# A change to a kernel

A Trainium2 kernel in raw Bass. Each change is traced through the code before it is run; then its result is given, and at the end why.

## The inputs

From the reference program:

~~~python
D_MODEL = 1024
BATCH = 1
SEQ = 256
DEPTH = 1
GRID_W = 64
CTX_LEN = 256
FNET_DIM = 512
FNET_GROUPS = 4
FNET_GROUP_DIM = FNET_DIM // FNET_GROUPS
HG_DIM = 512
HG_HEADS = 4
HG_HEAD_DIM = HG_DIM // HG_HEADS
HG_CHUNK = 16
D_FF = 2816
CONV_K = 3
N_MOD = 6
EPS = 1e-6
OFF_FNET = 0
OFF_Q = OFF_FNET + FNET_DIM
OFF_FF = OFF_Q + HG_DIM
OFF_FB = OFF_FF + HG_DIM
OFF_I = OFF_FB + HG_DIM
OFF_G = OFF_I + HG_DIM
OFF_GA = OFF_G + HG_DIM
OFF_GB = OFF_GA + D_MODEL
IN_DIM = OFF_GB + D_MODEL
CHUNK = 64
N_PREV_CHUNKS = 8
BAND = N_PREV_CHUNKS + 1
D_MIX = D_MODEL
HEAD_DIM = 64
ATTN_WIDTH = D_MIX // 2
N_ATTN_HEADS = ATTN_WIDTH // HEAD_DIM
CONV_WIDTH = D_MIX // 4
POOL_WIDTH = D_MIX - ATTN_WIDTH - CONV_WIDTH
POOL_WINDOWS = (2, 4, 8, 16)
N_POOL_GROUPS = len(POOL_WINDOWS)
POOL_GROUP = POOL_WIDTH // N_POOL_GROUPS
REL_CLIP = 128
D_IN = 3 * ATTN_WIDTH + 3 * CONV_WIDTH + POOL_WIDTH
D_FF_2 = 4 * D_MODEL
NEG_INF = -1e30
_drawn_inputs = setup_inputs
def setup_inputs(seed=0):
    out = dict(first_inputs(seed))
    for name, value in second_inputs(seed + 1).items():
        if name != "x":
            out[name + "_2"] = value
    return out
def setup_inputs(seed=0):
    import zlib
    import numpy as np
    out = dict(_drawn_inputs(seed))
    spreads = {}
    factors = {'ctx': 8.0,
     'c_ctx': 8.0,
     'hg_lb': 8.0,
     'hg_onorm_g': 4.155,
     'ffn_conv_b': 7.899,
     'q_norm_g_2': 8.0,
     'k_norm_g_2': 8.0,
     'rel_bias_2': 6.403}
    for name, (base, spread) in spreads.items():
        noise = np.random.default_rng([zlib.crc32(name.encode()), seed]).standard_normal(out[name].shape)
        drawn = base * np.exp(spread * noise) if base else spread * noise
        out[name] = jnp.asarray(drawn.astype(out[name].dtype))
    for name, factor in factors.items():
        out[name] = (out[name] * factor).astype(out[name].dtype)
    return out
~~~

## The kernel

This version passes the check below. Parts that the changes do not touch are left out, as marked.

~~~python
import numpy as np
import concourse.bass as bass
from concourse import mybir
F32 = mybir.dt.float32
F32R = mybir.dt.float32r
U8 = mybir.dt.uint8
ALU = mybir.AluOpType
ACT = mybir.ActivationFunctionType
AX = mybir.AxisListType
P = 128
T = 256
D = 1024
KT = D // P
# ... lines 14 to 36 left out
def chunk_plan():
# ... lines 38 to 47 left out
    for i in range(22):
        plan.append(("ffn_up", i, 2048))
# ... lines 50 to 62 left out
def weight_tables():
    plan = chunk_plan()
    place = {(name, i): n for n, (name, i, _) in enumerate(plan)}
    split = [(name, i) for name, i, _ in plan if name not in ("ada_p", "ada_hi")]
    turn = {key: q for q, key in enumerate(split)}
    by_pool, by_dve, both = [], [], []
# ... lines 69 to 76 left out
                 if by[q]] for q in range(len(split))]
    return plan, place, split, turn, by_pool, by_dve, both, lo_marks
def product_tables(split):
    ends, groups, claimed, emptied = {}, 0, {}, []
    for name, i in split:
        n = {"w_a": 2, "w_b": 2}.get(name, 1)
        if name == "w_in" and 2 <= i < 8 or (name, i) in (("w_out", 3), ("w_out_2", 3)):
            n = 2
        if (name, i) in (("ffn_down", 10), ("w_mlp2", 15)):
            n = 4
        groups += n
        ends[name, i] = groups
        if name == "w_in":
            e = ([("q_done", i + 1)] if i < 2 else [("f_sig", 2 * i - 3), ("f_sig", 2 * i - 2)] if i < 6 else
                 [("v_done", 2 * i - 11), ("v_done", 2 * i - 10)] if i < 8 else [("fu_done", i - 7)] if i < 10 else
                 [("sg_done", i - 9)] if i < 12 else [("ga_done", i - 11)] if i < 16 else [("gb_done", i - 15)])
        elif name in ("w_a", "w_b"):
            e = [(f"gate_{name[2]}", 2 * i + 1), (f"gate_{name[2]}", 2 * i + 2)]
        elif name in ("w_out", "w_out_2"):
            x = "x1" if name == "w_out" else "x3"
            e = [(x, 2 * i + 2)] if i < 3 else [(x, 7), (x, 8)]
        elif name == "ffn_up":
            e = [("conv", 16 * i + 16)]
        elif name == "w_in_2":
            e = [("proj", i + 1)] if i < 4 else [("val_2", 2 * i - 6)] if i < 6 else [("proj", i - 1)]
        elif name == "w_mlp1":
            e = [("relu", i + 1)]
        else:
            e = []
        claimed[name, i] = len(emptied)
        emptied += e
    return ends, claimed, emptied
MISC = [(f"c{n}", "c_silu", n + 1) for n in range(4)]
MISC += [("ada0", "shift_row", 1), ("colx", "rms_in", 1), ("ada1", "shift_row", 2), ("mod0", "mod", 3),
         ("mod1", "mod", 6), ("ada2", "shift_row", 3), ("ada3", "shift_row", 4), ("mod2", "mod", 9),
         ("mod3", "mod", 12), ("colc", "rms_in", 2), ("rowc", "h1_mul", 16)]
MISC += [(f"ctx_t{n}", "ktt", n + 1) for n in range(4)] + [(f"diag{n}", "diag_out", n + 1) for n in range(2)]
MISC += [(f"lev{n}", "lev_out", n + 1) for n in range(4)] + [(f"state{n}", "st_done", n + 1) for n in range(2)]
MISC += [(f"lev{n}", "lev_out", n + 1) for n in (4, 5)] + [(f"dft1{n}", "t1_done", 2 * n + 2) for n in range(2)]
MISC += [(f"lev{n}", "lev_out", n + 1) for n in range(6, 14)]
MISC += [(f"dft2{n}", "yf_fold", 2 * n + 2) for n in range(2)] + [(f"wide{n}", "wide_out", n + 1) for n in range(2)]
MISC += [(f"out{n}", "on_done", n + 1) for n in range(2)] + [("rdo_col", "rdo_rms", 1)]
MISC += [(f"rdo_row{n}", "rdo_gain", 2 * n + 2) for n in range(2)] + [("col1", "rms_x", 1)]
MISC2 = [("rows2", "rr_done", 2), ("qkc0", "qk_rms", 1), ("qkc1", "qk_rms", 2), ("qkc2", "qk_rms", 3),
         ("kn0", "k_norm", 1), ("qkc3", "qk_rms", 4), ("kn1", "k_norm", 2)]
MISC2 += [(f"sc{n}", "score", (4, 6, 8, 12, 14, 16)[n]) for n in range(6)]
MISC2 += [(f"pt{n}", "pt_done", n + 1) for n in range(6)] + [("pool", "pool_out", 2)]
MISC2 += [(f"av{n}", "mix_lo", n + 3) for n in range(2)] + [("col3", "rms_x", 2), ("rows3", "rr_done", 3)]
def misc_tables():
    where, before = {}, {}
    last = {}
    for n, (name, sem, value) in enumerate(MISC, 1):
        b = 3 + n % 5
        where[name], before[name] = b, last.get(b)
# ... lines 131 to 137 stand in the diff
        where[name], before[name] = b, last[b]
        last[b] = (sem, value)
    return where, before, acc1, [last[b] for b in (4, 5, 6, 7)]
SEMS = """vec_in c_in cctx_in ident_in x_in ctx_in raw0 raw1 raw2 raw3 ada_s0 ada_s1 ada_s2 ada_s3 ada_p0 ada_p1 ada_p2 stores
ones_set c2_silu lb_step lb_exp c_spread c_silu ada_dot ada_col shift_row shift_t mod sq_in sum_x sum_c col_in
rms_in rstd_in row_in h1_mul h1_hi h1_lo w_hi lo_pool lo_dve gemm q_done masks_set f_sig f_gate v_done xs_edge
one_minus scan k_ctx qf ks ctx_t ktt diag diag_out k_merged lev lev_out kf bp state_mm st_done dft1 t1_done
t1_mirror dft2 yf_even yf_fold yf_hi yf_lo wide wide_out o_mm on_done on_sq rdo_col rdo_rms rdo_rstd rdo_row
rdo_gain rdo_norm yh_hi yh_lo fu_done sg_done ga_done gb_done gate_a gate_b merged mg_hi mg_lo side mods x1 sq1
sq1_sum h2_mul h2_hi h2_lo mid conv silu gate a_hi a_lo x2 h3_hi sq2 h3_lo col2 rstd2 rms2 rr_done proj qk_sq qk_col
qk_rms qk_rstd k_row k_norm val_2 score_mm score row_max exp exp_rstd prob pt_mm pt_done x_norm pool_step pool_mm
pool_out conv_2 mix_hi mix_lo av x3 sq3 h4_hi h4_lo sq3_sum relu square f_hi f_lo tables_in late_in col_x rms_x
rstd_x row_x""".split()
def build(nc, io):
    s = {n: nc.alloc_semaphore(n) for n in SEMS}
    plan, place, split, turn, by_pool, by_dve, both, lo_marks = weight_tables()
    ends, claimed, emptied = product_tables(split)
    misc_bank, misc_free, acc1_free, acc2_free = misc_tables()
    starts = {split[q]: (ends[split[q - 1]] if q else 0) for q in range(len(split))}
    start = 16512
    cursor = [start]
    def put(name, shape, dt, offset):
        return nc.alloc_sbuf_tensor_at(name, shape, dt, offset=offset)
    def keep(name, shape, dt=F32):
        size = int(np.prod(shape[1:])) * (1 if dt == U8 else 4)
        t = put(name, shape, dt, cursor[0])
        cursor[0] += (size + 31) // 32 * 32
        return t
    raw = [keep(f"raw{i}", [P, CH]) for i in range(NRAW)]
    whi = [keep(f"whi{i}", [P, CH], F32R) for i in range(NHI)]
    wlo = [keep(f"wlo{i}", [P, CH], F32R) for i in range(NHI)]
    XR = keep("XR", [P, KT, T])
    con = keep("con", [P, NC])
    masks = keep("masks", [P, len(LEVELS), P], U8)
    vec = keep("vec", [P, NV])
    CB = keep("CB", [P, D])
    RC = keep("RC", [P, 64])
    ones = keep("ones", [P, T])
    eps = keep("eps", [P, 1])
    C2 = keep("C2", [P, KT, 2])
    MOD = keep("MOD", [P, 16, 2])
    warmed = keep("warmed", [P, 1])
    A1 = keep("A1", [P, KT, 2])
    MODX = keep("MODX", [P, 32])
    A2 = keep("A2", [P, KT])
    LBE = keep("LBE", [P, 8])
    LBM = keep("LBM", [P, 4])
    LB = keep("LB", [P, 4])
    LB1 = keep("LB1", [P, 4])
    MX = keep("MX", [P, 16])
    SM = keep("SM", [P, 16])
    RR = keep("RR", [P, T])
    RR1 = keep("RR1", [P, T])
    GG = keep("GG", [P, KT])
    G2 = keep("G2", [P, KT, 2])
    base = cursor[0]
    def area(name, shape, kb, dt=F32):
        return put(name, shape, dt, base + int(kb * 1024))
# ... lines 196 to 202 left out
    bank = [nc.alloc_psum_tensor(f"bank{i}", [P, 512], F32) for i in range(8)]
    def product(name, i, j=0):
        return bank[(claimed[name, i] + j + 1) % 3]
# ... lines 206 to 209 left out
    def two(ap):
        return ap.rearrange("p (a t) -> p a t", a=2)
    CX = area("CX", [P, KT, T], 32)
    MASKF = area("MASKF", [P, len(LEVELS), P], 40)
    CBX = area("CBX", [P, D], 44)
    def at(t):
        return (start + [*raw, *whi, *wlo].index(t) * CH * 4 - base) / 1024
    ada_buf = {}
    for name, i, kb in (("ada_s", 0, at(whi[1])), ("ada_p", 0, at(wlo[1])), ("ada_s", 1, 64), ("ada_p", 1, 88),
                        ("ada_s", 2, 56), ("ada_p", 2, at(whi[2])), ("ada_s", 3, at(wlo[2]))):
        ada_buf[name, i] = area(f"{name}{i}", [P, CH], kb)
    ada_buf["ada_p", 3] = raw[0]
    CROW = area("CROW", [1, 2 * D], at(wlo[0]))
    MR = area("MR", [2, 4, 2 * P], 96)
    HN = area("HN", [P, 2, KT, T], 72)
    H1h = area("H1h", [P, 2, KT, T], 0, F32R)
    H1l = area("H1l", [P, 2, KT, T], 16, F32R)
    SPARE = [area(f"SPARE{i}", [P, D], 48 + 4 * i) for i in range(2)]
    F = area("F", [P, 2, 2, NH, T], 32)
    K = area("K", [P, 2, 2, NH, T], 48)
    Q = area("Q", [P, NH, T], 96)
    XS = area("XS", [P, 2, NH, T], 72)
    FU = area("FU", [P, NH, T], 76)
    SG = area("SG", [P, NH, T], 88)
    GA = area("GA", [P, 2 * NH, T], 8)
    GB = area("GB", [P, 2 * NH, T], 24)
    QFP = area("QF", [P, 2 * (NH * T + P)], 40)
    QF = QFP[:, 0:2 * NH * T].rearrange("p (d a t) -> p d a t", d=2, a=NH)
    QB = {h: QFP[:, 0:2 * (NH * T + h)].rearrange("p (two x) -> p two x", two=2) for h in LEVELS}
    KM = area("KM", [P, NH, T], 96)
    A = area("A", [P, 2, NH, T], 56)
    VX = area("VX", [P, 2, NH, P], 68)
    KS = area("KS", [P, NH, T], 72)
    KTT = area("KTT", [P, 2, 2, NH, P], 80)
    VC = area("VC", [P, 2, NH, P], 88)
    ST = area("ST", [P, 2, NH, P], 92)
    T1 = area("T1", [P, 2, NH, T], 80)
    YFh = area("YFh", [P, NH, T], 72, F32R)
    YFl = area("YFl", [P, NH, T], 76, F32R)
    YF = area("YF", [P, NH, T], 64)
    SQo = area("SQo", [P, NH, T], 80)
    RSo = area("RSo", [P, NH, T], 84)
    ON = area("ON", [P, NH, T], 64)
    YHh = area("YHh", [P, NH, T], 48, F32R)
    YHl = area("YHl", [P, NH, T], 52, F32R)
    MGh = area("MGh", [P, KT, T], 0, F32R)
    MGl = area("MGl", [P, KT, T], 16, F32R)
    SQ1 = area("SQ1", [P, KT, T], 48)
    TMP1 = area("TMP1", [P, KT, T], 40)
    H2h = area("H2h", [P, KT, T], 24, F32R)
    H2l = area("H2l", [P, KT, T], 32, F32R)
    BI = area("BI", [P, 8, 384], 72)
    PW = area("PW", [P, 2, P], 96)
    NA = 8
# ... lines 264 to 271 stand in the diff
    PP = area("PP", [P, 20, T], 0)
    SQq = [area(f"SQq{i}", [P, 2, T], 20 + 2 * i) for i in range(2)]
    PT = area("PT", [P, 3, 8, P], 56)
    VV = area("VV", [P, 2, NH, P], 68)
    SCR = area("SCR", [P, 8 * 384], 84)
    SX = [SCR[:, 0:8 * P].rearrange("p (h s) -> p h s", h=8), SCR[:, 8 * P:8 * 384].rearrange("p (h s) -> p h s", h=8)]
    MXh = area("MXh", [P, KT, T], 40, F32R)
    MXl = area("MXl", [P, KT, T], 48, F32R)
    Z = area("Z", [P, 2, T], 72)
    YC = area("YC", [P, 2, T], 74)
    M2 = area("M2", [P, 2, T], 76)
    M4 = area("M4", [P, 2, T], 78)
    M8 = area("M8", [P, T], 80)
    M16 = area("M16", [P, T], 81)
    PM = area("PM", [P, 2, T], 82)
    UP = area("UP", [P, 2, T], 97)
    SQ3 = area("SQ3", [P, KT, T], 72)
    H4h = area("H4h", [P, KT, T], 8, F32R)
    H4l = area("H4l", [P, KT, T], 16, F32R)
    NF = 8
    FH = area("FH", [P, NF, T], 24, F32R)
    FL = area("FL", [P, NF, T], 32, F32R)
    FR = [area(f"FR{i}", [P, 2, T], 88 + 2 * i) for i in range(2)]
    FQ = [area(f"FQ{i}", [P, 2, T], 92 + 2 * i) for i in range(2)]
    dft_l = c("dft_l").rearrange("p (t s n) -> p t s n", t=2, s=2)
    cw = v("conv_w").rearrange("p (f w) -> p f w", w=9)
    cw2 = v("conv_w_2").rearrange("p (f w) -> p f w", w=3)
    lbr = v("hg_lb").rearrange("p (r h) -> p r h", r=2)
    LBE2 = LBE[:, :].rearrange("p (r h) -> p r h", r=2)
    taps = [(dr, dc) for dr in (0, -1, 1) for dc in (0, -1, 1) if (dr, dc) != (0, 0)]
    H = P // 2
    def gates(d, head):
        return F[:, :, 1 - d, head, :]
    fx = F[:, 0, :, :, :].rearrange("p d a t -> p (d a t)")
    fall = F[:, :, :, :, :].rearrange("p x d a t -> p (x d a t)")
    kall = K[:, :, :, :, :].rearrange("p x d a t -> p (x d a t)")
    NT = NH * T
    def query_halves(h):
        q = QFP[:, 0:2 * (NT + h)].rearrange("p (two x) -> p two x", two=2)[:, :, 0:NT]
        return q.rearrange("p two (b z) -> p two b z", z=2 * h)[:, :, :, 0:h]
    def query_gates(h):
        return fx[:, h:2 * NT - h].rearrange("p (two x) -> p two x", two=2)[:, :, 0::2 * h]
    def key_halves(h):
        k = kall[:, 0:2 * (NT + h)].rearrange("p (two x) -> p two x", two=2)[:, :, 0:NT]
        return k.rearrange("p two (b z) -> p two b z", z=2 * h)[:, :, :, 0:h]
    def key_gates(h):
        return fall[:, 0:2 * (NT + h)].rearrange("p (two x) -> p two x", two=2)[:, ::-1, 0:NT:2 * h]
    def halves(ap, h):
        return ap.rearrange("p (b two h) -> p b two h", two=2, h=h)
    def weight_free(e, q):
        if q == 0:
            e.wait_ge(s["c_spread"], 4)
        elif q == 1:
            e.wait_ge(s["ada_dot"], 4)
# ... lines 326 to 330 left out
    def low_part(e, q, sem, cols):
# ... lines 332 to 335 left out
        for a in range(cols.start, cols.stop, step):
            part = slice(a, a + step)
            m = e.tensor_tensor(wlo[q % NHI][:, part], raw[place[split[q]] % NRAW][:, part],
                                whi[q % NHI][:, part].bitcast(F32), ALU.subtract)
        m.then_inc(s[sem], 1)
    def sync(e):
        def load(n):
            name, i, _ = plan[n]
            if n >= NRAW:
# ... lines 345 to 349 left out
                else:
                    for who, value in lo_marks[turn[gone]]:
# ... lines 352 to 372 left out
        for n in range(8, len(plan)):
            if n == place["ffn_up", 2] + 5:
# ... lines 375 to 382 left out
    def gpsimd(e):
# ... lines 384 to 390 left out
        for m, n in enumerate((4, 2, 1)):
# ... lines 392 to 403 left out
    def scalar(e):
        done = [0]
        def high(upto):
            while done[0] <= min(upto, len(split) - 1):
                q = done[0]
                done[0] += 1
                n = place[split[q]]
                weight_free(e, q)
                e.wait_ge(s[f"raw{n % NRAW}"], 16 * (n // NRAW + 1))
                e.activation(whi[q % NHI][:, :], raw[n % NRAW][:, :], ACT.Copy).then_inc(s["w_hi"], 1)
        def warm(func):
            e.activation(warmed[:, 0:1], eps[:, 0:1], func)
        def root(b, n, width, where, sem):
            e.activation(RC[:, where:where + n], bank[b][:, 0:n], ACT.Sqrt, bias=eps[:, 0:1],
# ... lines 418 to 422 left out
        e.activation(C2[:, :, :], v("c2").rearrange("p (k j) -> p k j", j=2), ACT.Silu).then_inc(s["c2_silu"], 1)
        e.wait_ge(s["lb_step"], 2)
        e.activation(LBE[:, :], LBE[:, :], ACT.Exp).then_inc(s["lb_exp"], 1)
        for n in range(4):
            row = CBX if n // 2 else CB
            e.wait_ge(s["c_spread"], n + 1)
            e.activation(row[:, n % 2 * 512:n % 2 * 512 + 512], bank[misc_bank[f"c{n}"]][:, :],
                         ACT.Silu).then_inc(s["c_silu"], 1)
# ... lines 431 to 434 left out
        def shift_copy(i):
            e.wait_ge(s["ada_col"], i + 1)
            e.activation(MR[:, i, :], bank[misc_bank[f"ada{i}"]][0:2, 0:2 * P], ACT.Copy).then_inc(s["shift_row"], 1)
# ... lines 438 to 447 left out
        high(0)
# ... lines 449 to 451 left out
        high(1)
# ... lines 453 to 455 left out
        high(2)
# ... lines 457 to 461 left out
        def merge_keys(li):
# ... lines 463 to 469 left out
            e.activation(halves(flat(KM[:, :, :]), h).rearrange("p b two z -> p two b z"), key_halves(h),
                         ACT.Copy).then_inc(s["k_merged"], 1)
        project_evict("w_in", 0, flat(Q[:, 0:2, :]), ACT.Silu, "q_done")
        input_high(1, range(0, 4))
        project_evict("w_in", 1, flat(Q[:, 2:4, :]), ACT.Silu, "q_done")
        input_high(1, range(4, 8))
        high(3)
        for i in range(2, 20):
            high(i + 2)
# ... lines 479 to 488 left out
            elif i < 8:
                two_ = slice(2 * (i - 6), 2 * (i - 6) + 2)
                for j, dst in enumerate((VC, VX)):
                    e.wait_ge(s["gemm"], starts["w_in", i] + j + 1)
                    e.activation(dst[:, :, two_, :],
                                 product("w_in", i, j)[:, :].rearrange("p (t f c) -> p t f c", t=2, f=2),
                                 ACT.Copy).then_inc(s["v_done"], 1)
            elif i < 10:
                e.wait_ge(s["k_ctx"], 8)
                project_evict("w_in", i, flat(FU[:, 2 * (i - 8):2 * (i - 8) + 2, :]), ACT.Copy, "fu_done")
            elif i < 12:
                e.wait_ge(s["state_mm"], 2)
                project_evict("w_in", i, flat(SG[:, 2 * (i - 10):2 * (i - 10) + 2, :]), ACT.Silu, "sg_done")
# ... lines 502 to 505 left out
            if i == 6:
                for n in range(4):
                    e.wait_ge(s["ctx_t"], n + 1)
                    e.activation(flat(KTT[:, n // 2, n % 2, :, :]), bank[misc_bank[f"ctx_t{n}"]][:, :],
                                 ACT.Copy).then_inc(s["ktt"], 1)
                for t in range(2):
                    e.wait_ge(s["diag"], t + 1)
                    e.activation(A[:, t, :, t * P:(t + 1) * P],
                                 bank[misc_bank[f"diag{t}"]][:, :].rearrange("p (h t) -> p h t", h=NH),
                                 ACT.Copy).then_inc(s["diag_out"], 1)
                merge_keys(0)
            if i == 9:
                for d in range(2):
                    e.wait_ge(s["state_mm"], d + 1)
                    e.activation(flat(ST[:, d, :, :]), bank[misc_bank[f"state{d}"]][:, :],
                                 ACT.Copy).then_inc(s["st_done"], 1)
            if i == 10:
                for t in range(2):
                    src = bank[misc_bank[f"dft1{t}"]][:, :].rearrange("p (g n) -> p g n", g=NH)
                    e.wait_ge(s["dft1"], t + 1)
                    e.activation(T1[:, t, :, 0:H + 1], src[:, :, 0:H + 1], ACT.Copy).then_inc(s["t1_done"], 1)
                    e.activation(T1[:, t, :, P + 1:P + H], src[:, :, H + 1:P], ACT.Copy).then_inc(s["t1_done"], 1)
            if 7 <= i < 13:
                merge_keys(i - 6)
            if i == 14:
                for gp in range(2):
                    y = YF[:, 2 * gp:2 * gp + 2, :]
                    e.wait_ge(s["dft2"], gp + 1)
                    e.activation(y[:, :, 0:P + 1], two(bank[misc_bank[f"dft2{gp}"]][:, :])[:, :, 0:P + 1],
                                 ACT.Copy).then_inc(s["yf_even"], 1)
                    e.wait_ge(s["yf_fold"], 2 * gp + 2)
                    e.activation(YFh[:, 2 * gp:2 * gp + 2, :], y, ACT.Copy).then_inc(s["yf_hi"], 1)
                for d in range(2):
                    ts = slice(P, T) if d == 0 else slice(0, P)
                    e.wait_ge(s["wide"], d + 1)
                    e.activation(A[:, d, :, ts], bank[misc_bank[f"wide{d}"]][:, :].rearrange("p (h t) -> p h t", h=NH),
                                 ACT.Copy).then_inc(s["wide_out"], 1)
            if i == 15:
                e.wait_ge(s["yf_lo"], 2)
                for hp in range(2):
                    e.wait_ge(s["o_mm"], hp + 1)
                    e.activation(flat(ON[:, 2 * hp:2 * hp + 2, :]), bank[misc_bank[f"out{hp}"]][:, :],
                                 ACT.Copy).then_inc(s["on_done"], 1)
                    e.wait_ge(s["on_done"], hp + 1)
                    e.activation(SQo[:, 2 * hp:2 * hp + 2, :], ON[:, 2 * hp:2 * hp + 2, :],
                                 ACT.Square).then_inc(s["on_sq"], 1)
            if i == 16:
                e.wait_ge(s["rdo_col"], 1)
                root(misc_bank["rdo_col"], 8, P, 8, "rdo_rms")
            if i == 17:
                for hp in range(2):
                    e.wait_ge(s["rdo_norm"], hp + 1)
                    e.activation(YHh[:, 2 * hp:2 * hp + 2, :], ON[:, 2 * hp:2 * hp + 2, :],
                                 ACT.Copy).then_inc(s["yh_hi"], 1)
        high(turn["w_b", 1])
        for i in range(2):
            high(turn["w_b", i] + 2)
            for n in (2 * i, 2 * i + 1):
                e.wait_ge(s["merged"], n + 1)
                e.activation(MGh[:, 2 * n:2 * n + 2, :], GA[:, 2 * n:2 * n + 2, :], ACT.Copy).then_inc(s["mg_hi"], 1)
        warm(ACT.Sqrt)
        for i in range(4):
            high(turn["w_out", i] + 2)
            for f, n in ([(2 * i, 2)] if i < 3 else [(6, 1), (7, 1)]):
                e.wait_ge(s["x1"], f + n)
                e.activation(SQ1[:, f:f + n, :], XR[:, f:f + n, :], ACT.Square).then_inc(s["sq1"], 1)
        e.wait_ge(s["col_x"], 1)
        root(misc_bank["col1"], 2, D, 0, "rms_x")
        warm(ACT.Silu)
        for k in range(KT):
            e.wait_ge(s["h2_mul"], k + 1)
            e.activation(H2h[:, k, :], TMP1[:, k, :], ACT.Identity, bias=MODX[:, 8 + k:9 + k]).then_inc(s["h2_hi"], 1)
        def gated_high(i):
# ... lines 579 to 585 stand in the diff
                b = product("ffn_up", i)
                e.wait_ge(s["gemm"], ends["ffn_up", i])
                if i >= 4:
                    e.wait_ge(s["gate"], i - 3)
                for j in range(2):
                    f = i + 22 * j
                    e.activation(Y[i % 4][:, j, :], b[:, j * T:(j + 1) * T], ACT.Identity, bias=v("conv_b", f, 1),
                                 scale=cw[:, f, 4:5]).then_inc(s["mid"], 1)
                high(turn["ffn_up", i] + 3)
            if i >= 2:
# ... lines 596 to 602 stand in the diff
                high(turn["ffn_down", (i - 5) // 2] + 2)
        high(turn["ffn_down", 10] + 2)
        e.wait_ge(s["mods"], 4)
        for i in range(4):
            e.wait_ge(s["x2"], 2 * i + 2)
            for k in (2 * i, 2 * i + 1):
                e.activation(H3h[:, k, :], XR[:, k, :], ACT.Identity, scale=GG[:, k:k + 1]).then_inc(s["h3_hi"], 1)
            e.activation(SQ2[:, 2 * i:2 * i + 2, :], XR[:, 2 * i:2 * i + 2, :], ACT.Square).then_inc(s["sq2"], 1)
        def qk_squares(i):
            e.wait_ge(s["proj"], i + 1)
            if i >= 2:
                e.wait_ge(s["qk_col"], i - 1)
            e.activation(SQq[i % 2][:, :, :], PP[:, 2 * i:2 * i + 2, :], ACT.Square).then_inc(s["qk_sq"], 1)
        def qk_root(i):
            e.wait_ge(s["qk_col"], i + 1)
            root(misc_bank[f"qkc{i}"], 8, 64, 16 + 8 * i, "qk_rms")
        high(turn["w_in_2", 0] + 2)
        e.wait_ge(s["rstd2"], 3)
        e.activation(RC[:, 0:4], RC[:, 0:4], ACT.Sqrt).then_inc(s["rms2"], 1)
        high(turn["w_in_2", 1] + 2)
        e.wait_ge(s["row_x"], 2)
        b = bank[misc_bank["rows2"]]
        e.activation(RR1[:, :], b[:, T:2 * T], ACT.Copy).then_inc(s["rr_done"], 1)
        e.activation(RR[:, :], b[:, 0:T], ACT.Copy).then_inc(s["rr_done"], 1)
        qk_squares(0)
        qk_squares(1)
        qk_root(0)
        high(turn["w_in_2", 2] + 2)
        qk_squares(2)
        qk_root(1)
        high(turn["w_in_2", 3] + 2)
        qk_squares(3)
        qk_root(2)
        high(turn["w_in_2", 4] + 2)
        qk_root(3)
        high(turn["w_in_2", 6] + 2)
        def exponents(g):
            for t in range(2):
                e.wait_ge(s["row_max"], 2 * g + 2)
                for n in range(4 * g, 4 * g + 4):
                    at_ = 8 * g + 4 * t + n % 4
                    e.activation(SX[t][:, n, :], SX[t][:, n, :], ACT.Exp, bias=MX[:, 8 * t + n:8 * t + n + 1],
                                 accum_out=SM[:, at_:at_ + 1]).then_inc(s["exp"], 1)
        def turn_probabilities(g):
            for n in range(3):
                e.wait_ge(s["pt_mm"], 3 * g + n + 1)
                e.activation(PT[:, n, 4 * g:4 * g + 4, :].rearrange("p a b -> p (a b)"),
                             bank[misc_bank[f"pt{3 * g + n}"]][:, :], ACT.Copy).then_inc(s["pt_done"], 1)
        exponents(0)
        high(turn["w_in_2", 7] + 2)
        exponents(1)
        high(turn["w_in_2", 8] + 2)
        turn_probabilities(0)
        high(turn["w_in_2", 9] + 2)
        turn_probabilities(1)
        e.wait_ge(s["pool_out"], 2)
        e.activation(MXh[:, 6:8, :], UP[:, :, :], ACT.Copy).then_inc(s["mix_hi"], 1)
        e.wait_ge(s["conv_2"], 8)
        e.activation(MXh[:, 4:6, :], YC[:, :, :], ACT.Copy).then_inc(s["mix_hi"], 1)
        for tp in range(2):
            e.wait_ge(s["av"], tp + 1)
            e.activation(MXh[:, 2 * tp:2 * tp + 2, :], two(bank[misc_bank[f"av{tp}"]][:, :]),
                         ACT.Copy).then_inc(s["mix_hi"], 1)
        warm(ACT.Sqrt)
        for i in range(4):
            high(turn["w_out_2", i] + 2)
# ... lines 669 to 674 left out
        high(turn["w_mlp1", 0] + 2)
# ... lines 676 to 678 left out
        e.activation(RR[:, :], bank[misc_bank["rows3"]][:, 0:T], ACT.Copy).then_inc(s["rr_done"], 1)
        for i in range(18):
            if i < 16:
                high(turn["w_mlp1", i] + 2)
# ... lines 683 to 688 left out
                e.activation(FH[:, at_:at_ + 2, :], FQ[i % 2][:, :, :], ACT.Copy).then_inc(s["f_hi"], 1)
            if i >= 2:
                high(turn["w_mlp2", i - 2] + 2)
    def vector(e):
# ... lines 693 to 699 left out
        def reciprocal(n, where, wait, sem):
            e.wait_ge(s[wait[0]], wait[1])
            e.reciprocal(RC[:, where:where + n], RC[:, where:where + n]).then_inc(s[sem], 1)
# ... lines 703 to 729 left out
        def scales(t, j):
            n = t.stop - t.start
            where = slice(8 + t.start, 8 + t.stop)
            e.tensor_tensor(MOD[:, where, j], MOD[:, where, j], v("ada_b", where.start, n).unsqueeze(2),
# ... lines 734 to 736 left out
            e.scalar_tensor_tensor(A1[:, t, j], MOD[:, where, j], 1.0, v("norm1_g", t.start, n).unsqueeze(2),
# ... lines 738 to 740 left out
        def modulation(i):
# ... lines 742 to 744 left out
            e.tensor_tensor(MOD[:, 2 * i:2 * i + 2, :],
                            bank[misc_bank[f"mod{i}"]][:, 0:4].rearrange("p (f j) -> p f j", j=2),
# ... lines 747 to 777 left out
        for m, n in enumerate((4, 2, 1)):
# ... lines 779 to 787 left out
        input_tiles(0, XR, bank[0], [0, 1])
        modulation(1)
        input_tiles(0, XR, bank[0], [2, 3])
# ... lines 791 to 794 left out
        input_tiles(0, XR, bank[0], [4, 5])
# ... lines 796 to 798 left out
        input_tiles(0, XR, bank[0], [6, 7])
# ... lines 800 to 804 left out
        input_tiles(1, CX, bank[misc_bank["rowc"]], range(0, 4))
        input_tiles(1, CX, bank[misc_bank["rowc"]], range(4, 8))
# ... lines 807 to 854 left out
        def level(li):
            for t in range(2):
# ... lines 857 to 861 left out
                e.copy_predicated(A[:, t, :, t * P:(t + 1) * P], masks[:, li, :].unsqueeze(1).to_broadcast([P, NH, P]),
                                  bank[misc_bank[f"lev{2 * li + t}"]][:, :].rearrange("p (h t) -> p h t", h=NH)
# ... lines 864 to 866 left out
        for i in range(2, 20):
# ... lines 868 to 890 left out
            if i == 14:
                for gp in range(2):
                    y = YF[:, 2 * gp:2 * gp + 2, :]
                    sin = two(bank[misc_bank[f"dft2{gp}"]][:, :])[:, :, P + 1:T]
# ... lines 895 to 904 left out
            if i == 17:
                e.wait_ge(s["sg_done"], 2)
                e.wait_ge(s["on_sq"], 2)
                for hp in range(2):
                    e.wait_ge(s["rdo_row"], hp + 1)
                    for j in range(2):
                        h = 2 * hp + j
                        e.scalar_tensor_tensor(RSo[:, h, :], bank[misc_bank[f"rdo_row{hp}"]][:, j * T:(j + 1) * T],
# ... lines 913 to 920 left out
        e.wait_ge(s["ga_done"], 4)
        for n in range(4):
            e.wait_ge(s["gemm"], starts["w_a", 0] + n + 1)
            e.tensor_tensor(flat(GA[:, 2 * n:2 * n + 2, :]), product("w_a", n // 2, n % 2)[:, :], flat(GA[:, 2 * n:2 * n + 2, :]),
                            ALU.mult).then_inc(s["gate_a"], 1)
        e.wait_ge(s["gb_done"], 4)
        for n in range(4):
            f = slice(2 * n, 2 * n + 2)
            e.wait_ge(s["gemm"], starts["w_b", 0] + n + 1)
            e.tensor_tensor(flat(GB[:, f, :]), product("w_b", n // 2, n % 2)[:, :], flat(GB[:, f, :]), ALU.mult).then_inc(s["gate_b"], 1)
            e.wait_ge(s["gate_b"], n + 1)
            e.wait_ge(s["gate_a"], n + 1)
            e.tensor_tensor(GA[:, f, :], GA[:, f, :], GB[:, f, :], ALU.add).then_inc(s["merged"], 1)
            e.wait_ge(s["mg_hi"], n + 1)
            e.tensor_tensor(MGl[:, f, :], GA[:, f, :], MGh[:, f, :].bitcast(F32), ALU.subtract).then_inc(s["mg_lo"], 1)
        e.wait_ge(s["side"], 24)
        e.tensor_tensor(MODX[:, 0:24], MODX[:, 0:24], v("ada_b", 16, 24), ALU.add).then_inc(s["mods"], 1)
        e.wait_ge(s["mods"], 1)
        e.tensor_copy(G2[:, :, 0], ones[:, 0:KT]).then_inc(s["mods"], 1)
        e.tensor_tensor(G2[:, :, 1], v("final_g"), v("final_g"), ALU.mult).then_inc(s["mods"], 1)
        e.tensor_tensor(GG[:, :], v("final_g"), v("norm1_g_2"), ALU.mult).then_inc(s["mods"], 1)
        e.scalar_tensor_tensor(A2[:, :], MODX[:, 16:24], 1.0, v("norm2_g"), ALU.add, ALU.mult).then_inc(s["mods"], 1)
        def add_to_x(src, f, gate, sem):
            for k in f:
                e.scalar_tensor_tensor(XR[:, k, :], src[:, k % 2 * T:k % 2 * T + T],
                                       1.0 if gate is None else MODX[:, gate + k:gate + k + 1], XR[:, k, :],
                                       ALU.mult, ALU.add).then_inc(s[sem], 1)
        def project(name, gate, x, sq, sq_sem, sum_sem, lower):
            for i in range(3):
                e.wait_ge(s["gemm"], starts[name, i] + 1)
                add_to_x(product(name, i), (2 * i, 2 * i + 1), gate, x)
                lower((2 * i, 2 * i + 1))
                if i:
                    e.wait_ge(s[sq_sem], i + 1)
                    if i == 2:
                        e.wait_ge(s[sum_sem], 1)
                    e.tensor_tensor(sq[:, 0:2, :], sq[:, 0:2, :], sq[:, 2 * i:2 * i + 2, :],
                                    ALU.add).then_inc(s[sum_sem], 1)
            for j in range(2):
                e.wait_ge(s["gemm"], starts[name, 3] + j + 1)
                add_to_x(product(name, 3, j), (6 + j,), gate, x)
                lower((6 + j,))
        project("w_out", 0, "x1", SQ1, "sq1", "sq1_sum", lambda ks: None)
        reciprocal(2, 0, ("rms_x", 1), "rstd_x")
        e.wait_ge(s["row_x"], 1)
        e.wait_ge(s["mods"], 5)
        e.wait_ge(s["x1"], 8)
        def h2_low(k):
            e.wait_ge(s["h2_hi"], k + 1)
            e.scalar_tensor_tensor(H2l[:, k, :], TMP1[:, k, :], MODX[:, 8 + k:9 + k], H2h[:, k, :].bitcast(F32),
                                   ALU.add, ALU.subtract).then_inc(s["h2_lo"], 1)
        for k in range(KT):
            e.scalar_tensor_tensor(TMP1[:, k, :], XR[:, k, :], A2[:, k:k + 1], bank[misc_bank["row1"]][:, 0:T],
                                   ALU.mult, ALU.mult).then_inc(s["h2_mul"], 1)
            if k:
                h2_low(k - 1)
        h2_low(KT - 1)
        def convolve(i):
            y = Y[i % 4]
            b = product("ffn_up", i)
            n = 16 * i
            e.wait_ge(s["mid"], 2 * i + 2)
            for m, (dr, dc) in enumerate(taps):
                for j in range(2):
                    f = i + 22 * j
                    z = b[:, j * T:(j + 1) * T].rearrange("p (r c) -> p r c", c=64)
                    o = y[:, j, :].rearrange("p (r c) -> p r c", c=64)
                    r0, r1, c0, c1 = max(0, -dr), min(4, 4 - dr), max(0, -dc), min(64, 64 - dc)
                    tap = 3 * (dr + 1) + dc + 1
                    if m:
                        e.wait_ge(s["conv"], n + 2 * m - 1 + j)
                    e.scalar_tensor_tensor(o[:, r0:r1, c0:c1], z[:, r0 + dr:r1 + dr, c0 + dc:c1 + dc],
                                           cw[:, f, tap:tap + 1], o[:, r0:r1, c0:c1], ALU.mult,
                                           ALU.add).then_inc(s["conv"], 1)
# ... lines 995 to 1006 stand in the diff
                gated(i - 2)
            if i in SIDE_FFN:
                side(1)
            if i < 22:
                convolve(i)
            if i >= 2:
                gated_low(i - 2)
        e.wait_ge(s["side"], 32)
        e.tensor_tensor(MODX[:, 24:32], MODX[:, 24:32], v("ada_b", 40, 8), ALU.add).then_inc(s["mods"], 1)
        e.wait_ge(s["mods"], 6)
        def h3_low(i):
            for k in (2 * i, 2 * i + 1):
                e.wait_ge(s["h3_hi"], k + 1)
                e.scalar_tensor_tensor(H3l[:, k, :], XR[:, k, :], GG[:, k:k + 1], H3h[:, k, :].bitcast(F32),
                                       ALU.mult, ALU.subtract).then_inc(s["h3_lo"], 1)
        low(turn["w_in_2", 0])
        for i in range(4):
            e.wait_ge(s["gemm"], starts["ffn_down", 10] + i + 1)
            add_to_x(bank[4 + i], (2 * i, 2 * i + 1), 24, "x2")
            if i:
                h3_low(i - 1)
        h3_low(3)
        b = bank[misc_bank["col2"]]
        e.wait_ge(s["col2"], 4)
        e.tensor_scalar(RC[:, 0:2], b[:, 0:4:2], 1.0 / D, EPS, ALU.mult, ALU.add).then_inc(s["rstd2"], 1)
        e.tensor_scalar(RC[:, 2:4], b[:, 1:4:2], 1.0 / D, None, ALU.mult).then_inc(s["rstd2"], 1)
        e.wait_ge(s["rstd2"], 2)
        e.scalar_tensor_tensor(RC[:, 2:4], RC[:, 0:2], EPS, RC[:, 2:4], ALU.mult, ALU.add).then_inc(s["rstd2"], 1)
        reciprocal(4, 0, ("rms2", 1), "rstd2")
        def project_in(i):
            e.wait_ge(s["gemm"], starts["w_in_2", i] + 1)
            if i == 0:
                e.wait_ge(s["rr_done"], 2)
            e.tensor_tensor(PP[:, 2 * i:2 * i + 2, :], two(product("w_in_2", i)[:, :]),
                            RR[:, :].unsqueeze(1).to_broadcast([P, 2, T]), ALU.mult).then_inc(s["proj"], 1)
        def values_2(i):
            two_ = slice(2 * (i - 4), 2 * (i - 4) + 2)
            e.wait_ge(s["gemm"], starts["w_in_2", i] + 1)
            for t in range(2):
                e.tensor_scalar(VV[:, t, two_, :],
                                product("w_in_2", i)[:, t * T:(t + 1) * T].rearrange("p (f c) -> p f c", f=2),
                                RC[:, 2 + t:3 + t], None, ALU.mult).then_inc(s["val_2"], 1)
        def qk_rstd(i):
            reciprocal(8, 16 + 8 * i, ("qk_rms", i + 1), "qk_rstd")
        def k_norm(i):
            x = flat(PP[:, 2 * i:2 * i + 2, :])
            e.wait_ge(s["k_row"], i - 1)
            e.wait_ge(s["qk_sq"], i + 1)
            e.scalar_tensor_tensor(x, x, v("k_g"), bank[misc_bank[f"kn{i - 2}"]][:, :], ALU.mult,
                                   ALU.mult).then_inc(s["k_norm"], 1)
        bi = BI[:, :, :].rearrange("p a b -> p (a b)")
        def scores(g):
            if g == 0:
                e.wait_ge(s["late_in"], 32)
            for m, (t, n0, per) in enumerate(((0, 4 * g, 4), (1, 4 * g, 2), (1, 4 * g + 2, 2))):
                ns = P * (t + 1)
                b = bank[misc_bank[f"sc{3 * g + m}"]]
                e.wait_ge(s["score_mm"], 3 * g + m + 1)
                for n in range(per):
                    h = HORDER[n0 + n]
                    col = 16 + 8 * (h // 4) + 2 * (2 * (h // 2 % 2) + t) + h % 2
                    off = 8 * P * t + (n0 + n) * ns
                    e.scalar_tensor_tensor(SX[t][:, n0 + n, :], b[:, n * ns:(n + 1) * ns], RC[:, col:col + 1],
# ... lines 1070 to 1082 left out
        def pooling():
# ... lines 1084 to 1094 left out
            for n, (f, src, w) in enumerate(((0, M2[0:64, 0, :], 2), (0, M4[64:128, 0, :], 4), (1, M8[0:64, :], 8),
# ... lines 1096 to 1147 left out
        for f in range(2):
            e.tensor_scalar(UP[:, f, :], bank[misc_bank["pool"]][:, f * T:(f + 1) * T], v("pool_scale", f, 1), None,
# ... lines 1150 to 1155 left out
        for tp in range(2):
            mix_low(two(bank[misc_bank[f"av{tp}"]][:, :]), 2 * tp, 3 + tp)
# ... lines 1158 to 1165 left out
        for i in range(18):
            if i < 16:
                low(turn["w_mlp1", i] + 2)
# ... lines 1169 to 1185 left out
            if i >= 2:
                low(turn["w_mlp2", i - 2] + 2)
        for i in range(4):
            e.wait_ge(s["gemm"], starts["w_mlp2", 15] + i + 1)
            add_to_x(bank[4 + i], (2 * i, 2 * i + 1), None, "x3")
    def tensor(e):
        def weights(name, i):
            q = turn[name, i]
# ... lines 1194 to 1204 left out
        def misc(name):
            if misc_free[name]:
                e.wait_ge(s[misc_free[name][0]], misc_free[name][1])
            return bank[misc_bank[name]]
# ... lines 1209 to 1212 left out
        def rows(b, cols, sem):
            for i, col in enumerate(cols):
                m = e.matmul(b[:, i * P:(i + 1) * P], col, ident, start=True, stop=True)
            m.then_inc(s[sem], 1)
        def by_tokens(b, h, l, xh, xl, ready=None):
            part = lambda w, k: w[:, :].rearrange("p (f k c) -> p f k c", f=2, k=KT)[:, :, k, :]
            for k in range(KT):
                if ready is not None:
                    ready(k)
                for t in range(2):
                    out = b[:, t * T:(t + 1) * T].rearrange("p (f c) -> p f c", f=2)
                    th, tl = xh[:, k, t * P:(t + 1) * P], xl[:, k, t * P:(t + 1) * P]
                    for n, (x, w) in enumerate(((th, part(h, k)), (tl, part(h, k)), (th, part(l, k)))):
# ... lines 1226 to 1228 left out
        def transposes(name, sem, srcs):
            b = misc(name)
            for n, src in enumerate(srcs):
# ... lines 1232 to 1277 left out
        rows(bank[0], [wide(0), wide(1)], "row_in")
# ... lines 1279 to 1309 left out
        def pair(name, i, xh, xl, ks=range(KT), ready=None, apart=False, midway=None):
            h, l = weights(name, i)
            bs = [group(name, i), group(name, i, 1)] if apart else [group(name, i)] * 2
            todo = [(n, k, j) for j in range(2) for n, k in enumerate(ks)] if apart else [
                (n, k, j) for n, k in enumerate(ks) for j in range(2)]
# ... lines 1315 to 1324 left out
        for i in range(2, 20):
# ... lines 1326 to 1336 left out
            elif i < 8:
                h, l = weights("w_in", i)
                for j, x in enumerate((1, 0)):
# ... lines 1340 to 1470 left out
        def contract(name, j, xh, xl, slots, hi_sem, lo_sem, per, last):
# ... lines 1472 to 1476 left out
            for m_, (n, f) in enumerate(todo):
# ... lines 1478 to 1481 left out
                m = mm3(bank[4 + f // 2][:, f % 2 * T:(f % 2 + 1) * T], h, l, (n * KT + f) * P, xh[:, k % slots, :],
# ... lines 1483 to 1487 left out
        for i in range(24):
            if i < 22:
                pair("ffn_up", i, H2h, H2l, ready=h2_ready if i == 0 else None)
            if i >= 5 and i % 2:
                contract("ffn_down", (i - 5) // 2, AH, AL, NA, "a_hi", "a_lo", 1, 21)
        contract("ffn_down", 10, AH, AL, NA, "a_hi", "a_lo", 1, 21)
        def residual_columns(b, i):
# ... lines 1495 to 1499 left out
            m.then_inc(s["col2"], 1)
# ... lines 1501 to 1503 left out
        b2 = bank[misc_bank["col2"]]
        def midway_0():
            misc("col2")
# ... lines 1507 to 1530 left out
        def scores(g):
            for m_, (t, n0, per) in enumerate(((0, 4 * g, 4), (1, 4 * g, 2), (1, 4 * g + 2, 2))):
# ... lines 1533 to 1540 left out
        def turn_probabilities(g):
            for n, (t, c0) in enumerate(((0, 0), (1, 0), (1, P))):
# ... lines 1543 to 1644 left out
def constants():
# ... lines 1646 to 1656 left out
    both = np.stack([np.cos(ang) * s, -np.sin(ang) * s])
# ... lines 1658 to 1666 left out
    for n, h in enumerate(LEVELS):
        masks[:, n] = (i[:, None] // (2 * h) == i[None, :] // (2 * h)) & (i[:, None] // h != i[None, :] // h)
    return con, masks
def bias_rows(rel):
    t, s = np.arange(T)[:, None], np.arange(T)[None, :]
    full = rel[:, np.clip(t - s, -128, 128) + 128]
    full = np.where((s // 64 <= t // 64)[None], full, np.float32(-1e30)).astype(rel.dtype)
# ... lines 1674 to 1677 left out
def kernel(**inputs):
# ... lines 1679 to 1698 left out
    arrays = {
# ... lines 1700 to 1710 left out
        "ffn_up": tiles(g["ffn_up"][0], 2, [f for i in range(22) for f in (i, i + 22)]),
# ... lines 1712 to 1725 left out
~~~

## The check

Each version is built for the chip and then run in the instruction-level simulator with its race detector on. The run must end, and the outputs must be finite and agree with the reference within bounds. A version can fail by a data race, a semaphore race, a deadlock, NaN or inf, wrong values, a read of memory that it has not written, or a refusal by the build. The simulator fills memory that was never written with NaN and refuses most reads of bytes that still belong to an earlier tile.

## Change 1, to the kernel above

~~~diff
--- before.py
+++ after.py
@@ -131,7 +131,7 @@
         last[b] = (sem, value)
     where["row1"], before["row1"] = 3, last[3]
     acc1 = [last[b] for b in (4, 5, 6, 7)]
-    where["col2"], before["col2"] = 3, ("h2_mul", 8)
+    where["col2"], before["col2"] = 3, ("a_lo", 22)
     last = {3: ("rstd2", 2), **{4 + i: ("x2", 2 * i + 2) for i in range(4)}}
     for n, (name, sem, value) in enumerate(MISC2, 1):
         b = 3 + n % 5
@@ -264,8 +264,7 @@
     AH = area("AH", [P, NA, T], 0, F32R)
     AL = area("AL", [P, NA, T], 8, F32R)
     Y = [area(f"Y{i}", [P, 2, T], (56, 58, 64, 66)[i]) for i in range(4)]
-    SI = [area(f"SI{i}", [P, T], 60 + i) for i in range(2)]
-    AT = [area(f"AT{i}", [P, T], 62 + i) for i in range(2)]
+    SI, AT = bank[3][:, 0:T], bank[3][:, T:2 * T]
     SQ2 = area("SQ2", [P, KT, T], 48)
     H3h = area("H3h", [P, KT, T], 24, F32R)
     H3l = area("H3l", [P, KT, T], 32, F32R)
@@ -579,7 +578,7 @@
             e.wait_ge(s["gate"], i + 1)
             if i >= NA:
                 e.wait_ge(s["gemm"], ends["ffn_down", (i - NA) // 2])
-            e.activation(AH[:, i % NA, :], AT[i % 2][:, :], ACT.Copy).then_inc(s["a_hi"], 1)
+            e.activation(AH[:, i % NA, :], AT, ACT.Copy).then_inc(s["a_hi"], 1)
         for i in range(24):
             if i < 22:
                 high(turn["ffn_up", i] + 2)
@@ -596,7 +595,9 @@
                 gated_high(i - 2)
             if 1 <= i < 23:
                 e.wait_ge(s["conv"], 16 * (i - 1) + 15)
-                e.activation(SI[(i - 1) % 2][:, :], Y[(i - 1) % 4][:, 0, :], ACT.Silu).then_inc(s["silu"], 1)
+                if i == 1:
+                    e.wait_ge(s["h2_mul"], 8)
+                e.activation(SI, Y[(i - 1) % 4][:, 0, :], ACT.Silu).then_inc(s["silu"], 1)
             if i == 22:
                 warm(ACT.Sqrt)
             if i >= 5 and i % 2:
@@ -995,12 +996,12 @@
         def gated(i):
             e.wait_ge(s["silu"], i + 1)
             e.wait_ge(s["conv"], 16 * i + 16)
-            if i >= 2:
-                e.wait_ge(s["a_lo"], i - 1)
-            e.tensor_tensor(AT[i % 2][:, :], SI[i % 2][:, :], Y[i % 4][:, 1, :], ALU.mult).then_inc(s["gate"], 1)
+            if i:
+                e.wait_ge(s["a_lo"], i)
+            e.tensor_tensor(AT, SI, Y[i % 4][:, 1, :], ALU.mult).then_inc(s["gate"], 1)
         def gated_low(i):
             e.wait_ge(s["a_hi"], i + 1)
-            e.tensor_tensor(AL[:, i % NA, :], AT[i % 2][:, :], AH[:, i % NA, :].bitcast(F32),
+            e.tensor_tensor(AL[:, i % NA, :], AT, AH[:, i % NA, :].bitcast(F32),
                             ALU.subtract).then_inc(s["a_lo"], 1)
         for i in range(24):
             if i >= 2:
~~~

### Trace

1. The diff, hunk by hunk.
 - `misc_tables`: the wait before PSUM use "col2" (bank 3) changes from `("h2_mul", 8)` to `("a_lo", 22)`.
 - Buffers: four SBUF tiles SI[0..1] and AT[0..1], at 60 to 63 KiB, become one SI = `bank[3][:, 0:T]` and one AT = `bank[3][:, T:2 * T]`, each [128, 256] fp32. Both lie in PSUM bank 3.
 - `gated_high`: reads the single AT.
 - Scalar silu: writes the single SI, with an extra wait `h2_mul` 8 at i == 1.
 - `gated`: waits `a_lo >= i` for i > 0 instead of `a_lo >= i - 1` for i >= 2; reads SI and writes AT.
 - `gated_low`: reads the single AT.

2. Are the operands legal? `gated` takes SI from PSUM and `Y[i % 4]` from SBUF. `gated_low` takes AT from PSUM and AH from SBUF. Each has one PSUM tensor input, within VectorE's limit. The outputs into PSUM are fp32, so they are 4-byte writes. The bank has 512 fp32 columns, which 2 × 256 fills exactly. ScalarE may read and write PSUM. No matmul operand comes from bank 3, and AH and AL stay in SBUF.

3. Who else holds bank 3? `product` uses `(…) % 3`, which is banks 0 to 2. The ffn_down accumulators are `bank[4 + f // 2]`, banks 4 to 7. Before the loop, "row1" is in bank 3 (`where["row1"] … = 3`), read by the eight `h2_mul` instructions. The first new write is silu for tile 0 at i = 1, behind `e.wait_ge(s["h2_mul"], 8)`. Afterwards "col2" takes bank 3; its `misc("col2")` waits `a_lo` 22, the completion of gated_low(21), which is the last access to AT. gated(21), the last read of SI, is earlier through `gate`, `a_hi` and `a_lo`. Both ends of the bank's new life are covered. The body of `side` is left out, so nothing is claimed of it.

4. Can one AT serve every tile? Vector trip i runs gated(i-2), convolve(i), gated_low(i-2).
 - Trip 2: gated(0) writes AT and `gate` becomes 1. Scalar's gated_high(0) reads it and `a_hi` becomes 1. gated_low(0) waits for that, reads AT, and `a_lo` becomes 1.
 - Trip 3: gated(1) waits `a_lo` 1, so both readers of tile 0 are done.
 - Trip 23: gated(21) waits `a_lo` 21, after gated_low(20).
 The bytes of AT are safe.

5. Can one SI serve every tile? Scalar trip i ends with gated_high(i-2), then silu(i-1). gated_high(i-2) has waited `gate >= i - 1`, so gated(i-2) has finished reading SI. ScalarE's queue is FIFO, and silu(i-1) stands behind that wait. At i = 2, silu(1) follows `gate` 1; at i = 22, silu(21) follows `gate` 21. gated(i-1) then waits `silu >= i`. The bytes of SI are safe too.

6. Does any wait close a cycle? gated(i) now needs `a_lo` i, raised by VectorE one trip earlier and dependent on `a_hi` i. Scalar raises `a_hi` i in its trip i+1 after `gate` i. From i = 8, gated_high also waits `ends["ffn_down", (i - NA) // 2]`; at i = 8 this is ffn_down 0, which needs tiles 0 and 1 only, long since finished. `mid` for trip i waits `gate` i-3, which is earlier. "col2" waits `a_lo` 22, and ffn_down 10 ahead of it already needs the last tiles. No cycle appears.

7. Bytes are not the only unit in PSUM. The Trainium skill's page "PSUM — Partial Sum Buffer" states that two engines in one bank and quadrant at once raise PSUM_COLLISION, disjoint columns included, and that guarding goes by bank, not by address. SI and AT share bank 3 on all 128 partitions. Which accesses of the two engines are therefore ordered? There are four per tile: silu (ScalarE write), gated (VectorE read and write), gated_high (ScalarE read), gated_low (VectorE read).
 - silu(i) before gated(i): `silu >= i + 1`.
 - gated(i) before gated_high(i): `gate >= i + 1`.
 - gated_high(i) before gated_low(i): `a_hi >= i + 1`.
 - gated_low(i) against silu(i+1): this pair remains open. Take i = 0. silu(1) runs in scalar trip 2 right after gated_high(0), and its only own wait is `conv >= 31`, met by convolve(1) in vector trip 1. gated_low(0) runs in vector trip 2, after convolve(2), and waits `a_hi` 1. silu does not wait on `a_lo`, and gated_low does not wait on `silu`.

8. Does something indirect order that pair? convolve(i) waits `mid` 2i+2, and the `mid` activations of scalar trip i come before gated_high(i-2), so they say nothing of silu(i-1), which comes after it. The next `silu` wait is in gated(i-1), one vector trip later than gated_low(i-2). The next `a_lo` wait is vector's own. Nothing orders the pair in any trip from 2 to 22.

9. Could time keep them apart? In trips 2 to 21, VectorE runs the 16 instructions of convolve(i) between gated(i-2) and gated_low(i-2), so silu(i-1) would often be finished. Trip 22 has no convolve, since `if i < 22` is false, and scalar has no `mid` work either. gated(20) raises `gate` to 21; gated_high(20) reads AT and raises `a_hi` to 21. Then two instructions become ready together: gated_low(20) on VectorE, reading columns 256 to 511 of bank 3, and silu(21) on ScalarE, writing columns 0 to 255. The wait of silu(21) is `conv >= 16 * 21 + 15` = 351, already met by convolve(21) in trip 21. Both span 128 partitions and 256 columns, so they overlap in time as well as being unordered. The previous SBUF tiles had no banks, so this hazard is new.

10. Weighing. Values, bytes, legality, bank hand-over and progress all close. The open fault is the unordered ScalarE write of SI against the VectorE read of AT in bank 3, possible from trip 2 (silu(1) with gated_low(0)) and close to certain to coincide at trip 22. No competing fault comes earlier. The forecast is a PSUM bank conflict, reported as a race; the doubt is whether the detector counts banks or only bytes, which are disjoint here.

Verdict before the run: it fails with a data race (chance of passing: 14 in 100).

### Result

The version failed with a data race.

~~~text
PsumBankConflict: PSUM bank conflict (core 0): DVE READ(bank3) and the earlier Activation WRITE(bank3) both use PSUM bank 3, partitions 0-31, and nothing orders them: the earlier instruction is Activation instruction #155 and engine DVE is only synchronized with Activation instructions through #154.
Prior Instruction I-794 : ACT Activation wait:S[conv]>=31 out=[dt.float32@bank3_set:[[512, 128], [1, 256]]] in=[dt.float32@Y1_136_set:[[512, 128], [1, 256]], 0, 1, 0] func=ActivationFunctionType.Silu  update:S[silu]++1
Current Instruction I-1949 : DVE TensorTensor wait:S[a_hi]>=1 out=[dt.float32r@AL_134_set:[[2048, 128], [1, 256]]] in=[dt.float32@bank3_set+256:[[512, 128], [1, 256]], dt.float32@AH_133_set:[[2048, 128], [1, 256]]] op=AluOpType.subtract  update:S[a_lo]++1
~~~

## Trying a fix

Step 7 found this fault at i = 0: I-794, on `conv` 31, is silu(1) writing SI; I-1949, on `a_hi` 1, is gated_low(0) reading AT at bank3+256. VectorE knows ScalarE only through #154; silu(1) is #155. A `silu` wait in `gated_low` orders them.

~~~diff
--- before.py
+++ after.py
@@ -1002,4 +1002,5 @@
         def gated_low(i):
             e.wait_ge(s["a_hi"], i + 1)
+            e.wait_ge(s["silu"], min(i + 2, 22))
             e.tensor_tensor(AL[:, i % NA, :], AT, AH[:, i % NA, :].bitcast(F32),
                             ALU.subtract).then_inc(s["a_lo"], 1)
~~~

gated_low(i) now follows silu(i+1), and silu(i+2) already follows gated(i+1) through `gate`, so every bank 3 pair in the loop is ordered. The wait closes no cycle: silu(i+1) stands right behind gated_high(i), and its `conv` count comes from the previous vector trip. `min` caps the count at the 22 silus issued. The remaining risk is a use of bank 3 in left-out lines, such as `side`; a pass is likely. Chance of passing: 91 in 100.

The patched version passed the check.

The run confirms that no bank fault or deadlock remains in the simulated version, `side` included; the patched version was not run on a chip. The patch cures the fault: the added wait puts each SI write ahead of the AT read it could meet. It gives up the overlap of that pair and keeps the whole change. A wait for `a_lo` in front of silu is another place, with the opposite order.

## Why change 1 failed

The deciding rule is that of the Trainium skill's PSUM page: guard by bank and quadrant, not by address. Before the change, the pair lay in separate SBUF tiles, to which the PSUM rule does not apply.

A run on a chip can go wrong too: the page measures that colliding reads mostly return wrong data, while a write colliding only with a read, as here, landed intact.

The trace in hindsight. Steps 7 and 8 decided it, and they hold: they name the very pair in the message, which is that of trip 2. For trips in `SIDE_FFN`, step 8 rests on the left-out body of `side`.

Step 5's "ends with" is loose: `warm(ACT.Sqrt)` follows silu in trip 22, and in odd trips from 5 the call of `high` comes last. Neither touches bank 3, so its conclusion stands.

The view in steps 9 and 10 that the pair would nearly certainly coincide at trip 22 was a timing estimate, not run. It also depends on `SIDE_FFN`, whose value is not printed, since `side(1)` would run between `gated` and `gated_low`. Step 6 on ffn_down 0 needing tiles 0 and 1 rests partly on left-out lines of `contract`.

The result settles step 10's doubt: the detector counts banks, not only bytes. The trace named no second fault, and the patched version showed none.

To carry over. When SBUF scratch tiles move into one PSUM bank, list every pair of accesses by two different engines in the same 32-partition quadrant, disjoint columns and reads against reads included, and find what orders each.
